# A change to a kernel

A Trainium2 kernel in Tile. Each change is traced through the code before it is run; then its result is given, and at the end why.

## The inputs

From the reference program:

~~~python
D_MODEL = 1024
BATCH = 1
SEQ = 1024
DEPTH = 2
GLA_HEADS = 4
GLA_DK = 32
GLA_DV = 64
GLA_RANK = 16
GLA_GATE_TEMP = 16.0
DIFF_HEADS = 4
DIFF_HD = 64
DIFF_DV = 2 * DIFF_HD
HGRN_HEADS = 4
HGRN_DK = 64
HGRN_DV = 64
CHUNK = 16
Q_BLOCK = 128
ROPE_THETA = 10000.0
EPS = 1e-6
F_FLOOR = 1e-30
GLA_W = GLA_HEADS * GLA_DV
DIFF_W = DIFF_HEADS * DIFF_DV
HGRN_W = HGRN_HEADS * HGRN_DV
MIX_W = GLA_W + DIFF_W + HGRN_W
IN_SIZES = (
    GLA_HEADS * GLA_DK, GLA_HEADS * GLA_DK, GLA_W, GLA_W, GLA_RANK, GLA_RANK,
    DIFF_HEADS * 2 * DIFF_HD, DIFF_HEADS * 2 * DIFF_HD, DIFF_W, DIFF_W,
    HGRN_HEADS * HGRN_DK, HGRN_HEADS * HGRN_DK, HGRN_HEADS * HGRN_DK, HGRN_W, HGRN_W,
)
IN_W = sum(IN_SIZES)
DEPTH_2 = 1
CHUNK_2 = 64
PLE_DIM = 256
D_MIX = D_MODEL
D_CONV = D_MIX // 2
D_LRU = D_MIX - D_CONV
CONV_HEADS = 8
LRU_HEADS = 8
LRU_HEAD_DIM = D_LRU // LRU_HEADS
CONV_WIDTH = 31
LRU_CONV_WIDTH = 4
LRU_C = 8.0
N_GROUPS = 4
EXPERTS_PER_GROUP = 8
TOP_K = 2
def setup_inputs(seed=0):
    out = dict(first_inputs(seed))
    for name, value in second_inputs(seed + 1).items():
        if name != "x":
            out[name + "_2"] = value
    return out
def setup_inputs(seed=0):
    import zlib
    import numpy as np
    out = dict(_drawn_inputs(seed))
    spreads = {}
    factors = {'conv_dw_b_2': 3.787,
     'conv_ln_g_2': 3.069,
     'conv_ln_b_2': 5.168,
     'lru_b_r_2': 46.23,
     'lru_b_i_2': 29.845,
     'b_group_2': 5.073,
     'b_expert_2': 5.536,
     'g_ple_2': 8.0,
     'g_ple_proj_2': 3.886}
    for name, (base, spread) in spreads.items():
        noise = np.random.default_rng([zlib.crc32(name.encode()), seed]).standard_normal(out[name].shape)
        drawn = base * np.exp(spread * noise) if base else spread * noise
        out[name] = __import__('jax').numpy.asarray(drawn.astype(out[name].dtype))
    for name, factor in factors.items():
        out[name] = (out[name] * factor).astype(out[name].dtype)
    return out
~~~

## The kernel

This version passes the check below. Parts that the changes do not touch are left out, as marked.

~~~python
import math
from contextlib import ExitStack, contextmanager, nullcontext
import numpy as np
import concourse.bass as bass
import concourse.tile as tile
from concourse import mybir
from concourse.bass import ds
from concourse._compat import with_exitstack
F32 = mybir.dt.float32
F32R = mybir.dt.float32r
I32 = mybir.dt.int32
BF16 = mybir.dt.bfloat16
U32 = mybir.dt.uint32
AF = mybir.ActivationFunctionType
OP = mybir.AluOpType
AX = mybir.AxisListType
PSUM = bass.MemoryType.PSUM
DRAM = bass.MemoryType.DRAM
S = 1024
D = 1024
EPS = 1e-6
DEPTH = 2
NE = 32
# ... lines 24 to 32 stand in the diff
NB = 2 * S // 128 + NE
ORDER = [q for d in range(DBL) for q in [d] + list(range(DBL + (NE - DBL) * d // DBL, DBL + (NE - DBL) * (d + 1) // DBL))]
def _chunks():
    r = np.arange
    gq, gk, gv, gg, ga, dq, dk, dv, dg, hq, zf, zb, hi, hg = (
        0, 128, 256, 512, 768, 800, 1312, 1824, 2336, 2848, 3104, 3360, 3616, 3872)
    def z(h):
        return np.concatenate([r(zf + 64 * h, zf + 64 * h + 64), r(zb + 64 * h, zb + 64 * h + 64)])
    c = [
        ("g0", r(gg, gg + 256)),
        ("g6", r(hg, hg + 256)),
        ("g2", r(dg, dg + 256)),
        ("g4", r(dg + 256, dg + 512)),
        ("z0", np.concatenate([z(0), z(1)])),
        ("hq", r(hq, hq + 256)),
        ("hi", r(hi, hi + 256)),
        ("z2", np.concatenate([z(2), z(3)])),
        ("gx", r(gq, gq + 256)),
        ("ga", r(ga, ga + 32)),
        ("gv", r(gv, gv + 256)),
        ("dq0", r(dq, dq + 256)),
# ... lines 54 to 68 left out
def _constants():
    cols = []
    def add(name, a):
        a = np.asarray(a, np.float32).reshape(128, -1)
        CONST[name] = (sum(x.shape[1] for x in cols), a.shape[1])
        cols.append(a)
    i = np.arange(128)
    s, t = i[:, None], i[None, :]
    add("ident", np.eye(128))
    add("ones", np.ones((128, 128)))
# ... lines 79 to 86 left out
    one = np.ones((128, 16))
# ... lines 88 to 102 left out
def _vectors(I):
    cols = []
    def add(name, a):
        a = np.asarray(a).reshape(128, -1)
        VEC[name] = (sum(x.shape[1] for x in cols), a.shape[1])
        cols.append(a)
    dup = lambda a: np.concatenate([a, a], 0)
    for l in range(DEPTH):
        bf, bb = I["gla_ba_fwd"][l].reshape(2, 64), I["gla_ba_bwd"][l].reshape(2, 64)
        add(f"ba{l}", np.concatenate([bf, bb], 1).T)
        add(f"lb{l}", dup(I["hgrn_lb_logits"][l].reshape(4, 64).T))
# ... lines 114 to 116 left out
    ch = lambda a: a.reshape(4, 128).T
# ... lines 118 to 132 left out
def pack(I):
# ... lines 134 to 139 left out
    a["wp"] = np.stack([np.concatenate([_kt(I["w_in"][l][:, c]).reshape(-1) for _, c in CHUNKS])
# ... lines 141 to 170 left out
def r32(ap):
    return ap.bitcast(F32)
# ... lines 173 to 175 left out
def kernel_body(ctx: ExitStack, tc: tile.TileContext, A: dict, out: bass.AP, upto=99, dbg=None):
    nc = tc.nc
    V, G, SC, T, SY = nc.vector, nc.gpsimd, nc.scalar, nc.tensor, nc.sync
# ... lines 179 to 185 left out
    cpf = front.enter_context(tc.tile_pool(name="cpf", bufs=1))
    dr = ctx.enter_context(tc.tile_pool(name="dr", bufs=1, space=DRAM))
    SC.preload_act_table_set("natural_log_exp_and_others")
    ident_t = cp.tile([128, 128], F32, name="ident")
# ... lines 190 to 192 left out
    def C(name, n=None):
        o, w = CONST[name]
        return cst[:, o - 128:o - 128 + w]
# ... lines 196 to 198 left out
    ident = ident_t
    epsb = cp.tile([128, 1], F32, name="epsb")
    V.memset(epsb, EPS)
# ... lines 202 to 206 left out
    nlam = cpf.tile([128, 2], F32, name="nlam")
    wdn = cpf.tile([128, 2], F32, name="wdn")
    xd = dr.tile([S, D], F32, name="xd")
    sgd = dr.tile([8, 128, S], F32, name="sgd")
    yd = dr.tile([128, 8, S], F32, name="yd")
# ... lines 212 to 223 left out
    ANY = (AF.Copy, AF.Identity, AF.Square, AF.Abs)
    in_set = {}
    @contextmanager
    def act_set(name, first=False):
        bb = nc.cur_bb.bb
        edge = lambda: mybir.DependencyInfo(mybir.DependencyClass.NoSync, mybir.DependencyReason.DATA)
        ins = SC.preload_act_table_set(name)
        if first:
            tc.keep_in_program_order(ins)
        else:
            for prev in in_set.pop(0):
                tc.add_manual_dep(ins.ins, prev, edge(), reason="act_set")
# ... lines 236 to 238 left out
        for i in users:
            tc.add_manual_dep(i, ins.ins.name, edge(), reason="act_set")
        in_set[0] = [i.name for i in users] + [ins.ins.name]
# ... lines 242 to 244 left out
        SY.dma_start(t, bass.AP(tensor=a.tensor, offset=a.offset + row * D, ap=[[0, 128], [1, D]]))
        return t
    def rstd_of(pool, ss, n, tag):
        v = pool.tile([128, 1], F32, tag=tag, name="rv")
        SC.activation(v, ss, AF.Ln, bias=epsb, scale=1.0 / n)
        SC.activation(v, v, AF.Exp, scale=-0.5)
        return v
    def norm_T(pool, ps, x, wb, i, keep=None, at=None):
        ss = pool.tile([128, 1], F32, tag="ss", name="ss")
        jk = keep if keep is not None else pool.tile([128, D], F32, tag="xn", name="jk")
        SC.activation(jk, x, AF.Square, accum_out=ss)
# ... lines 256 to 261 left out
    def split_T(ps, src, th, tl, i, n):
        for g in range(0, n, 4):
            p = ps.tile([128, 4, 128], F32, tag="mm", name="pT")
            for j in range(4):
                T.transpose(p[:, j, :], src[:, (g + j) * 128:(g + j + 1) * 128], ident)
# ... lines 267 to 269 left out
    def load_w(pool, src, k, w, eng=None, tag="w", parts=2, spool=None, stag="ws"):
        wh = pool.tile([128, k, w], F32R, tag=tag + "h", name="wh")
        wl = pool.tile([128, k, w], F32R, tag=tag + "l", name="wl")
        n = k // parts
        for i in range(parts):
            t = slice(i * n, (i + 1) * n)
            s_ = (spool or pool).tile([128, n, w], F32, tag=stag, name="ws")
# ... lines 277 to 280 left out
    def load_full(pool, spool, src):
        wh = pool.tile([128, 8, D], F32R, tag="fh", name="wfh", bufs=1)
        wl = pool.tile([128, 8, D], F32R, tag="fl", name="wfl", bufs=1)
        for cc in range(4):
            for i in range(2):
                sl = (slice(None), slice(i * 4, i * 4 + 4), slice(cc * 256, cc * 256 + 256))
                s_ = spool.tile([128, 4, 256], F32, tag="ws", name="ws")
# ... lines 288 to 292 left out
        T.matmul(ps, ah, bh, start=first, stop=False)
        T.matmul(ps, ah, bl, start=False, stop=False)
        T.matmul(ps, al, bh, start=False, stop=last)
    def feat(ps_pool, w, c0, m, half):
        wh, wl = w
# ... lines 298 to 302 left out
    def tokm(ps_pool, w, n, i, c0=0, at=None, tag="acc"):
        wh, wl = w
# ... lines 305 to 313 left out
        SC.activation(b, b, AF.Exp, scale=-1.0)
        SC.activation(b, b, AF.Ln, bias=1.0)
        SC.activation(b, b, AF.Exp, scale=-1.0)
# ... lines 317 to 319 left out
        V.tensor_tensor(b, b, x, op=OP.mult)
# ... lines 321 to 329 left out
    def banks(n):
        b = stack()
        return [b] + [b.enter_context(tc.tile_pool(name=f"{t}{n}", bufs=k, space=PSUM))
                      for t, k in (("pa", 3), ("pm", 3), ("po", 2))]
    wst = stack()
    wp = wst.enter_context(tc.tile_pool(name="w0", bufs=2))
    bk, pa, pm, po = banks(0)
    with tc.tile_pool(name="p0", bufs=2) as p0:
# ... lines 338 to 353 left out
    V.tensor_scalar(dl, dl, 1.0, None, op0=OP.add)
# ... lines 355 to 360 left out
    def scan_prep(sw, l, lg, Q, K, hgrn, fi, Qi, dst, j):
# ... lines 362 to 367 left out
            V.tensor_tensor_scan(c[:, t], C("ones"), lg[:, t], 0.0, op0=OP.mult, op1=OP.add)
        sm = sw.tile([128, 32], F32, tag="sm", name="sm")
# ... lines 370 to 405 left out
        SC.activation(e, d, AF.Exp, scale=sc)
        SC.activation(d, d, AF.Exp, scale=-sc)
# ... lines 408 to 412 left out
        X = lambda k: bc(ex[:, k, :nb, None], [128, nb, bl])
# ... lines 414 to 421 left out
    def scan_intra(sw, ps, o, hgrn, v, hv, j):
# ... lines 423 to 432 left out
        for hh in range(1 if hgrn else 2):
# ... lines 434 to 436 left out
            pf = ps.tile([128, 4, 128], F32, tag="mm", name="pf")
# ... lines 438 to 469 left out
    def finish(pool, ps, f, half, oT, sq, onesm, dstf, tag="mm", eng=V):
        t = slice(half * 512, half * 512 + 512)
        sg = pool.tile([128, 512], F32, tag="sg", name="sg", bufs=1)
        SY.dma_start(sg, sgd[f][:, t])
        G.tensor_tensor(oT, oT, sg, op=OP.mult)
        p = ps.tile([128, 512], F32, tag=tag, name="pN")
        T.matmul(p, onesm, sq, start=True, stop=True)
        SC.activation(sq, p, AF.Ln, bias=epsb)
        SC.activation(sq, sq, AF.Exp, scale=-0.5)
        eng.tensor_tensor(oT, oT, sq, op=OP.mult)
# ... lines 480 to 498 left out
    def general_scans(l):
        fl = nc.values_load(flagi[0:1, l:l + 1], min_val=0, max_val=1, skip_runtime_bounds_check_because="0 or 1")
        st = ExitStack()
        wp = st.enter_context(tc.tile_pool(name=f"xw{l}", bufs=1))
# ... lines 503 to 506 left out
        with tc.If(fl > 0):
# ... lines 508 to 518 left out
            for n in range(6):
# ... lines 520 to 551 left out
                ones = C("ones")[:, 0:2] if hgrn else C("hone")
                with tc.For_i(0, 64) as dv:
# ... lines 554 to 563 left out
                    s_ = t_("s")
# ... lines 565 to 574 left out
            for f in (0, 1, 6, 7):
                for j in range(2):
                    t = slice(j * 512, j * 512 + 512)
                    oT, sq = t_("v", (128, 512)), t_("z", (128, 512))
                    for hh in range(2):
                        src = osd[4 + f, :, hh, t] if f < 2 else osd[2 * (f - 6) + hh, :, 0, t]
                        SY.dma_start(oT[hh * 64:hh * 64 + 64], src)
                    SC.activation(sq, oT, AF.Square)
                    finish(gp, pm, f, j, oT, sq, C("b64"), lambda y, t: SY.dma_start(yd[:, f, t], y))
        st.close()
    def small_constants():
        lam = VC("lam")
        SC.activation(sp[:, 0], lam, AF.Abs)
        SC.activation(sp[:, 0], sp[:, 0], AF.Exp, scale=-1.0)
        SC.activation(sp[:, 0], sp[:, 0], AF.Ln, bias=1.0)
# ... lines 590 to 594 left out
        with tc.tile_pool(name="lq", bufs=1) as lqp:
# ... lines 596 to 599 left out
            for l in range(DEPTH):
                li = 0.8 - 0.6 * math.exp(-0.3 * l)
                for i in range(2):
                    V.scalar_tensor_tensor(lt_, lqs[:, l, 2 * i], 1.0, lqs[:, l, 2 * i + 1],
                                           op0=OP.mult, op1=OP.mult, accum_out=la[:, i:i + 1])
                SC.activation(la, la, AF.Exp)
                V.tensor_sub(nlam[:, l:l + 1], la[:, 1:2], la[:, 0:1])
                V.tensor_scalar(nlam[:, l:l + 1], nlam[:, l:l + 1], -li, None, op0=OP.add)
                V.tensor_scalar(wdn[:, l:l + 1], VC(f"dn{l}"), 1.0 - li, None, op0=OP.mult)
    for l in range(DEPTH):
        p1 = stack()
        st = p1.enter_context(tc.tile_pool(name=f"st{l}", bufs=2))
        sv = p1.enter_context(tc.tile_pool(name=f"sv{l}", bufs=1))
        sw = p1.enter_context(tc.tile_pool(name=f"sw{l}", bufs=1))
        def gates(f0):
            w = load_w(wp, wsrc(l, f"g{f0}"), 8, 256)
            wn = VC(f"gn{l}") if f0 == 0 else VC(f"hn{l}") if f0 == 6 else wdn[:, l:l + 1]
            for ff in range(2):
                for half in range(2):
                    p = feat(pa, w, ff * 128, 128, half)
                    g = sigm(st, p, [128, 512])
                    V.scalar_tensor_tensor(g, p, wn, g, op0=OP.mult, op1=OP.mult)
                    SY.dma_start(sgd[f0 + ff][:, half * 512:half * 512 + 512], g)
        def spill_q(p, n, half, scale):
            g = st.tile([128, 512], F32, tag="q", name="g")
            SC.activation(g, p, AF.Copy, scale=scale)
# ... lines 626 to 637 left out
        def hgrn_gate(h, zc, j):
            pz = sw.tile([128, 512], F32, tag="tmp", bufs=4, name="pz")
            SC.activation(pz, zc, AF.Exp, scale=-1.0, accum_out=far[:, 2, h * 2 + j:h * 2 + j + 1])
            SC.activation(zc, pz, AF.Ln, bias=1.0)
            SC.activation(zc, zc, AF.Exp, scale=-1.0)
            V.scalar_tensor_tensor(pz, pz, oml[:, l, h:h + 1], zc, op0=OP.mult, op1=OP.mult)
            lg = sw.tile([128, 512], F32, tag="tmp", bufs=4, name="lg")
            SC.activation(lg, zc, AF.Ln, bias=lbs[:, l, h:h + 1], scale=oml[:, l, h:h + 1])
            return lg, pz
        def scan_out(hgrn, f, parts, v, hvs):
            for half in range(2):
                oT = sw.tile([128, 512], F32, tag="oT", name="oT", bufs=1)
                sq = sw.tile([128, 512], F32, tag="sq", name="sq", bufs=1)
                p = po.tile([128, 4, 128], F32, tag="o", name="pO")
                for c in range(4):
                    n = half * 4 + c
                    if hgrn:
                        for hh, (As, s_, qi) in enumerate(parts):
                            q0 = hh * 64
                            T.matmul(p[q0:q0 + 64, c, :], v[:, n, hvs[hh]:hvs[hh] + 64], As[half][0][:, c, :],
                                     start=True, stop=False)
                            T.matmul(p[q0:q0 + 64, c, :], s_[:, n, :], qi[:, n * 128:(n + 1) * 128],
                                     start=False, stop=True)
                    else:
                        As, s_, qi = parts[0]
                        for hh in range(2):
                            q0 = hh * 64
                            T.matmul(p[q0:q0 + 64, c, :], v[:, n, hvs[hh]:hvs[hh] + 64], As[half][hh][:, c, :],
                                     start=True, stop=False)
                        T.matmul(p[:, c, :], s_[:, n, :], qi[:, n * 128:(n + 1) * 128], start=False, stop=True)
                pf = p.rearrange("p c t -> p (c t)")
                SC.activation(oT, pf, AF.Copy)
                SC.activation(sq, pf, AF.Square)
                finish(sw, pm, f, half, oT, sq, C("b64"), lambda y, t: SY.dma_start(yd[:, f, t], y))
        hiv = sv.tile([128, 8, 256], F32, tag="vv", name="hiv")
        def hgrn_pair(hp, zs):
            with tc.high_priority(AHEAD):
                Sp = sw.tile([128, 2, 8, 64], F32, tag="S", name="S")
                lgk = {}
                for hh in range(2):
                    h = 2 * hp + hh
                    qi = sw.tile([128, S], F32, tag="Qi", name="Qi", bufs=2)
                    g8 = sw.tile([128, 8], F32, tag="g8", name="g8", bufs=2)
                    U = sw.tile([128, 8, 64], F32, tag="U", name="U", bufs=1)
                    As = []
                    for j in range(2):
                        t = slice(j * 512, j * 512 + 512)
                        lg, kk = hgrn_gate(h, zs[hh * 2 + j], j)
                        Q = load_dup(h // 2, (h % 2) * 64, j, "Q")
                        o = scan_prep(sw, l, lg, Q, kk, True, h * 2 + j, qi[:, t], {"g": g8}, j)
                        a, pU = scan_intra(sw, pm, o, True, hiv, h * 64, j)
                        SC.activation(U[:, j * 4:j * 4 + 4, :], pU, AF.Copy)
                        As.append(a)
                    lgk[hh] = (As, scan_states(Sp[:, hh], U, g8), qi)
# ... lines 692 to 699 left out
        for i in range(8):
            p = tokm(pa, wi, 256, i)
            SC.activation(hiv[:, i, :], p[:, :256], AF.Copy)
# ... lines 703 to 716 left out
        for half in range(2):
            t = slice(half * 512, half * 512 + 512)
            p = feat(pa, wg, 0, 32, half)
            SC.activation(gaT[:, t], p[:32], AF.Copy)
        wv = load_w(wp, wsrc(l, "gv"), 8, 256)
        gvv = sv.tile([128, 8, 256], F32, tag="vv", name="gvv")
        for i in range(8):
            p = tokm(pa, wv, 256, i)
            SC.activation(gvv[:, i, :], p[:, :256], AF.Copy)
        with tc.high_priority(AHEAD):
            for tt in range(2):
                qi = sw.tile([128, S], F32, tag="Qi", name="Qi", bufs=2)
                g8 = sw.tile([128, 8], F32, tag="g8", name="g8", bufs=2)
                U = sw.tile([128, 8, 128], F32, tag="U", name="U", bufs=1)
                As = []
                for j in range(2):
                    t = slice(j * 512, j * 512 + 512)
                    p = pm.tile([128, 512], F32, tag="mm", name="pu")
                    T.matmul(p, wa_sb[:, l, tt, :], gaT[:, t], start=True, stop=True)
# ... lines 736 to 738 left out
                    SC.activation(au, p, AF.Abs, bias=ba)
                    V.tensor_scalar(mu, p, ba, 0.0, op0=OP.add, op1=OP.min)
                    SC.activation(au, au, AF.Exp, scale=-1.0)
                    SC.activation(au, au, AF.Ln, bias=1.0)
                    lg = sw.tile([128, 512], F32, tag="tmp", bufs=4, name="lg")
                    V.tensor_sub(lg, mu, au)
                    Q, K = load_dup(2, tt * 64, j, "Q"), load_dup(3, tt * 64, j, "K32")
                    o = scan_prep(sw, l, lg, Q, K, False, 8 + tt * 2 + j, qi[:, t], {"g": g8}, j)
                    a, pU = scan_intra(sw, pm, o, False, gvv, tt * 128, j)
                    for hh in range(2):
                        V.tensor_scalar(U[:, j * 4:j * 4 + 4, hh * 64:hh * 64 + 64], pU[:, :, hh * 64:hh * 64 + 64],
                                        C("hone")[:, hh:hh + 1], None, op0=OP.mult)
                    As.append(a)
                Sg = sw.tile([128, 8, 128], F32, tag="S", name="S")
                s_ = scan_states(Sg, U, g8)
                scan_out(False, tt, [(As, s_, qi)], gvv, [tt * 128, tt * 128 + 64])
# ... lines 755 to 758 left out
        def place(at, shape, dt, **kw):
            if at[1] in ("st", "sh"):
                kw["bufs"] = 2
            return at[0].tile(shape, dt, tag=at[1], name="pl", **kw)
        def rope(n, hp, i, w, acc, tr, at, eng=G):
# ... lines 764 to 771 left out
            eng.tensor_tensor(t1[:, 0::2], t1[:, 0::2], t2[:, 1::2], op=OP.subtract)
            eng.tensor_tensor(t1[:, 1::2], t1[:, 1::2], t2[:, 0::2], op=OP.add)
# ... lines 774 to 776 left out
            for hh in range(2):
                for ii in range(2):
                    T.transpose(pT[:, hh, ii * 128:ii * 128 + 128],
                                asm[0][:, ii, hh * 4:hh * 4 + 4].rearrange("p b d -> p (b d)"), ident)
            h = place(at[2], [128, 2, 256], F32)
            rope.last = SC.activation(h, pT, AF.Copy, scale=0.125 if n == 0 else 1.0)
# ... lines 783 to 785 left out
        def values(hp, i, w, acc, at):
            p = tokm(acc[0], w, 256, i, tag=acc[1])
            h = place(at[2], [128, 256], F32)
            SC.activation(h, p[:, :256], AF.Copy)
            SY.dma_start(dvd[2 * hp:2 * hp + 2, :, i * 128:i * 128 + 128].rearrange("h p c -> p h c"),
                         h.rearrange("p (h c) -> p h c", h=2))
        at1 = ((st, "q"), (st, "t2r"), (st, "sgb"))
        for n, nm in enumerate(("dq", "dk")):
            w = load_w(wp, wsrc(l, f"{nm}0"), 8, 256)
            for i in range(8):
                rope(n, 0, i, w, (pa, "acc"), (pa, "acc"), at1)
        w = load_w(wp, wsrc(l, "dv0"), 8, 256)
        for i in range(8):
            values(0, i, w, (pa, "acc"), at1)
        wq1 = load_w(wp, wsrc(l, "dq1"), 8, 256)
        if l == 0 and "sgd" in dbg:
            SY.dma_start(dbg["sgd"], sgd)
        p1.close()
        bk.close()
        general_scans(l)
        if upto < 2:
            return
        hst = stack()
        hp_ = hst.enter_context(tc.tile_pool(name=f"ah{l}", bufs=1))
        p2 = stack()
        aw = p2.enter_context(tc.tile_pool(name=f"aw{l}", bufs=2))
# ... lines 812 to 817 stand in the diff
            else:
                a = 2 if h == 2 else 6
                Q, K, v = r32(ATh[:, a:a + 2]), r32(ATl[:, a]), r32(ATl[:, a + 1])
            if h == 0:
                Q = Q.rearrange("p (c k) t -> p c (k t)", c=2)
                v = v.rearrange("p k t -> p (k t)")
            else:
                K = K.rearrange("p (c t) -> p c t", c=2)
            loads = []
            for d_ in range(2):
                rows = slice(d_ * 64, d_ * 64 + 64)
                loads.append(lambda rows=rows: SY.dma_start(Q[rows], qd[h]))
# ... lines 830 to 896 stand in the diff
            def step(n, i):
                if n not in got:
                    got[n] = load_w(wp, wsrc(l, ("dq1", "dk1", "dv1")[n]), 8, 256)
                if n < 2:
                    rope(n, 1, i, got[n], (tp, "t"), (tp, "t"), at2, V if n == 0 and i < 4 else G)
                else:
                    values(1, i, got[n], (tp, "t"), at2)
                if i == 2 and n < 2:
                    with tc.issue_after(rope.last.ins):
                        got[n + 1] = load_w(wp, wsrc(l, ("dq1", "dk1", "dv1")[n + 1]), 8, 256)
            return [lambda n=n, i=i: step(n, i) for n in range(3) for i in range(8)]
        wo = {}
        def wo_load(cc):
            tags = {2: ("QS", "KH"), 3: ("KL", "v")}.get(cc, ("wh", "wl"))
            wh, wl = ((wp if cc < 2 else hp_).tile([128, 8, 256], F32R, tag=t, name="wo") for t in tags)
            wo[cc] = (wh, wl)
# ... lines 913 to 922 stand in the diff
        def next_loads(h):
            l_ = ops[h + 1]["loads"] if h + 1 in ops else []
            return [l_.pop(0) for _ in range(min(PER, len(l_)))]
        ops = {0: head_prep(0)}
# ... lines 927 to 933 stand in the diff
            else:
# ... lines 935 to 950 stand in the diff
        p3 = stack()
        yp = p3.enter_context(tc.tile_pool(name=f"oy{l}", bufs=1))
        xp = p3.enter_context(tc.tile_pool(name=f"ox{l}", bufs=2))
        bk, pa, pm, po = banks(l + 1)
        wpost = row_bc(yp, 2 + l, "wpost")
        wnext = row_bc(yp, 1 if l == 0 else 4, "wnext")
        def projected(i):
            r0 = slice(i * 128, (i + 1) * 128)
            jk = xp.tile([128, 512], mybir.dt.bfloat16, tag="jk", name="jk", bufs=1)
            ss = xp.tile([128, 2], F32, tag="ss2", name="ss")
            for j, t in enumerate(("st", "sh")):
                ym = hp_.tile([128, 4, 128], F32, tag=t, name="ym", bufs=2)
                f = slice(4 * j, 4 * j + 4)
                SY.dma_start(ym, yd[:, f, r0])
                SC.activation(ATh[:, f, r0], ym, AF.Copy)
                V.tensor_tensor(ATl[:, f, r0], ym, r32(ATh[:, f, r0]), op=OP.subtract)
            ps = []
            for c in range(2):
                p = po.tile([128, 512], F32, tag="o", name="pK") if c else pa.tile([128, 512], F32, tag="acc", name="pK")
                for n in range(2):
                    wh, wl = wo[2 * c + n]
                    for k in range(8):
                        mm3(p[:, n * 256:n * 256 + 256], ATh[:, k, r0], ATl[:, k, r0], wh[:, k, :], wl[:, k, :],
                            k == 0, k == 7)
                SC.activation(jk, p, AF.Square, accum_out=ss[:, c:c + 1])
                ps.append(p)
            return i, ss, ps
        def normed(i, ss, ps):
            r0 = slice(i * 128, (i + 1) * 128)
# ... lines 980 to 987 left out
            G.tensor_tensor(x, x, y, op=OP.add)
# ... lines 989 to 992 left out
        late = projected(0)
        for i in range(8):
            now = projected(i + 1) if i < 7 else None
            normed(*late)
            late = now
# ... lines 998 to 1001 left out
    def half(j):
        return slice(j * 512, j * 512 + 512)
# ... lines 1004 to 1008 left out
    bt = bst.enter_context(tc.tile_pool(name="bt", bufs=1))
# ... lines 1010 to 1022 left out
    def conv_tile(f):
        w = load_w(wp, A["w2in"][f], 8, 256, G)
        u = shifted("u")
        for j in range(2):
            us = u[:, 32 + j * 512:544 + j * 512]
            SC.activation(us, feat(pa, w, 0, 128, j), AF.Copy)
            sg = bt.tile([128, 512], F32, tag="sg", name="sgc", bufs=2)
            SC.activation(sg, feat(pa, w, 128, 128, j), AF.Sigmoid)
            G.tensor_tensor(us, us, sg, op=OP.mult)
        for t in (half(0), half(1)) if f == 0 else (slice(0, S),):
            y, at = Y[f][:, t], lambda k: u[:, 2 + k + t.start:2 + k + t.stop]
            SC.activation(y, at(0), AF.Identity, scale=cw[:, f, 0:1], bias=VC("cb")[:, f:f + 1])
# ... lines 1035 to 1037 left out
        SC.activation(z, u[:, 32:32 + S], AF.Copy, scale=cw[:, f, 30:31])
        for k in range(31 - POOL_TAPS, 30):
            q = bt.tile([128, S], F32, tag="tap", name="tap", bufs=2)
            SC.activation(q, u[:, 2 + k:2 + k + S], AF.Copy, scale=cw[:, f, k:k + 1])
            G.tensor_tensor(z, z, q, op=OP.add)
        V.tensor_tensor(Y[f], Y[f], z, op=OP.add)
    def lru_gates(f, behind=None):
        w = load_w(wp, A["w2in"][4 + f], 8, 256, G)
        u = shifted("ul")
        ge = L[f]
        for j in range(2):
            SC.activation(u[:, 32 + j * 512:544 + j * 512], feat(pa, w, 0, 128, j), AF.Copy)
        for j in range(2):
            with tc.issue_after(behind.ins) if behind else nullcontext():
# ... lines 1052 to 1054 left out
            SC.activation(gx, p, AF.Copy)
            SC.activation(g, p, AF.Square)
            V.tensor_scalar(g, g, 0.044715, 1.0, op0=OP.mult, op1=OP.add)
            G.tensor_tensor(g, g, gx, op=OP.mult)
            SC.activation(g, g, AF.Sigmoid, scale=2.0 * math.sqrt(2.0 / math.pi))
            G.tensor_tensor(gx, gx, g, op=OP.mult)
        uu = bt.tile([128, 32 + S], F32, tag="u", name="uu", bufs=4)[:, :S]
        SC.activation(uu, u[:, 29:29 + S], AF.Identity, scale=lw[:, f, 0:1], bias=VC("lcb")[:, f:f + 1])
# ... lines 1063 to 1066 left out
        for j in range(2):
            t = half(j)
            p = pm.tile([128, 512], F32, tag="mm", name="pr")
            T.matmul(p, lwri[:, 0, f, :], uu[:, t], start=True, stop=True)
            SC.activation(r_[:, t], p, AF.Sigmoid, bias=VC("br")[:, f:f + 1])
            p = pm.tile([128, 512], F32, tag="mm", name="pi")
            T.matmul(p, lwri[:, 1, f, :], uu[:, t], start=True, stop=True)
            ig = bt.tile([128, 512], F32, tag="g", name="ig", bufs=2)
            SC.activation(ig, p, AF.Sigmoid, bias=VC("bi")[:, f:f + 1])
            G.tensor_tensor(uu[:, t], uu[:, t], ig, op=OP.mult)
        SC.activation(m, r_, AF.Tanh, scale=sp[:, 1, f:f + 1])
        return r_, m, uu
    def lru_scan(f, r_, m, uu, eng):
        return list(lru_parts(f, r_, m, uu, eng))
    def lru_parts(f, r_, m, uu, eng):
        a2 = bt.tile([128, S], F32, tag="tap", name="a2", bufs=2)
        yield SC.activation(a2, r_, AF.Exp, scale=sp[:, 3, f:f + 1])
        V.scalar_tensor_tensor(m, a2, 1.0, m, op0=OP.add, op1=OP.mult)
        yield SC.activation(r_, r_, AF.Exp, scale=sp[:, 2, f:f + 1])
        yield SC.activation(m, m, AF.Ln, scale=2.0 ** 40, bias=cns[:, 1:2])
        yield SC.activation(m, m, AF.Exp, scale=0.5, bias=cns[:, 0:1])
        eng.tensor_tensor(uu, uu, m, op=OP.mult)
        V.tensor_tensor_scan(uu, r_, uu, 0.0, op0=OP.mult, op1=OP.add)
        eng.tensor_tensor(L[f], L[f], uu, op=OP.mult)
    def conv_stats():
        pmu, pvar = ([po.tile([128, 512], F32, tag="o", name=n) for j in range(2)] for n in ("pmu", "pvar"))
        for j in range(2):
            for f in range(4):
                T.matmul(pmu[j], C("ones"), Y[f][:, half(j)], start=f == 0, stop=f == 3)
        for j in range(2):
            for f in range(4):
                y = Y[f][:, half(j)]
                V.scalar_tensor_tensor(y, pmu[j], -1.0 / 512, y, op0=OP.mult, op1=OP.add)
                sq = bt.tile([128, 512], F32, tag="sg", name="sq", bufs=2)
                SC.activation(sq, y, AF.Square)
                conv_stats.last = T.matmul(pvar[j], C("ones"), sq, start=f == 0, stop=f == 3)
        return pvar
    def conv_norm(ps):
        for j in range(2):
            rs = bt.tile([128, 512], F32, tag="sg", name="rsl", bufs=2)
            SC.activation(rs, ps[j], AF.Ln, bias=epsb, scale=1.0 / 512)
            SC.activation(rs, rs, AF.Exp, scale=-0.5)
            for f in range(4):
                V.tensor_tensor(Y[f][:, half(j)], Y[f][:, half(j)], rs, op=OP.mult)
    def conv_silu():
        for f in range(4):
            g, b = VC("lng")[:, f:f + 1], VC("lnb")[:, f:f + 1]
            for j in range(2):
                y = Y[f][:, half(j)]
                sg = bt.tile([128, 512], F32, tag="sg", name="sgl", bufs=2)
                SC.activation(sg, y, AF.Sigmoid, scale=g, bias=b)
                V.tensor_scalar(y, y, g, b, op0=OP.mult, op1=OP.add)
                V.tensor_tensor(y, y, sg, op=OP.mult)
    def split_y(f):
# ... lines 1121 to 1123 left out
        else:
            SC.activation(ATh[:, f, :], y, AF.Copy)
        (V if f % 2 else G).tensor_tensor(ATl[:, f, :], y, r32(ATh[:, f, :]), op=OP.subtract)
    with act_set("sigmoid_and_others", True):
        for f in range(4):
            conv_tile(f)
        with tc.high_priority(LRU_AHEAD):
            ops = [lru_gates(0), lru_gates(1)]
    with tc.high_priority(2 * LRU_AHEAD):
        stats = conv_stats()
    with act_set(EXPLN):
        with tc.high_priority(LRU_AHEAD):
            for f in range(2):
                lru_scan(f, *ops[f], G)
        with tc.high_priority(2 * LRU_AHEAD):
            conv_norm(stats)
    with act_set("sigmoid_and_others"):
        with tc.high_priority(LRU_AHEAD // 3):
            ops = [lru_gates(2), lru_gates(3, conv_stats.last)]
# ... lines 1143 to 1145 left out
    two = [lru_parts(f + 2, *ops[f], V) for f in range(2)]
# ... lines 1147 to 1165 left out
    rings = [xw.enter_context(tc.tile_pool(name="raw", bufs=4, side="right"))]
    turn = [0]
    def raw():
        j = turn[0] % 10
        turn[0] += 1
# ... lines 1171 to 1173 left out
    def raw_r(shape):
        j = turn[0] % 10
        turn[0] += 1
        return rings[j >= 4].tile(shape, F32R, tag="raw", name="raw_r")
    pTh, pTl = raw_r([128, 8, 2, 128]), raw_r([128, 8, 2, 128])
    def ple_T(i):
        p = pm.tile([128, 2, 128], F32, tag="mm", name="ppT")
        for k in range(2):
            T.transpose(p[:, k, :], p_raw[:, i, k * 128:(k + 1) * 128], ident)
        SC.activation(pTh[:, i], p, AF.Copy)
        V.tensor_sub(pTl[:, i], p, r32(pTh[:, i]))
    b2 = stack()
    xp = b2.enter_context(tc.tile_pool(name="cx", bufs=2))
# ... lines 1187 to 1191 left out
        load_x.last = SY.dma_start(x, xd[i * 128:(i + 1) * 128, :])
# ... lines 1193 to 1197 left out
        SY.dma_start(rbb, bass.AP(tensor=A["rb"].tensor, offset=A["rb"].offset, ap=[[0, 128], [1, 36]]))
# ... lines 1199 to 1204 left out
    def half_product(i, c):
# ... lines 1206 to 1209 left out
        for k in range(8):
            for n in range(2):
                wh, wl = wch[2 * c + n]
# ... lines 1213 to 1242 left out
    late = projected(0)
    for i in range(8):
        now = projected(i + 1) if i < 7 else None
        routed(*late)
        late = now
# ... lines 1248 to 1260 left out
    r2 = ctx.enter_context(tc.tile_pool(name="r2", bufs=1))
# ... lines 1262 to 1271 left out
    run = r2.tile([128, 256], F32, name="run")
# ... lines 1273 to 1281 left out
    def slots(pool, ps, blk, pos, nb, dst, tags=("ohp", "ohb", "val", "tok"), **vb):
        ohp = []
        for n in range(2):
            ohp.append(pool.tile([128, 8, 128], BF16, tag=tags[0], name="ohp", bufs=2))
# ... lines 1286 to 1303 left out
        ins = V.tensor_scalar(dst[:, 0], t[:, 1], 0.0, None, op0=OP.max)
# ... lines 1305 to 1308 left out
    ew = ews.enter_context(tc.tile_pool(name="ew", bufs=2))
    rings.append(xw.enter_context(tc.tile_pool(name="raw2", bufs=6, side="right")))
    ewx = xw.enter_context(tc.tile_pool(name="ewx", bufs=3, side="right"))
    first = []
    def first_weights(n):
        src = A[n][0].rearrange("(k p) f -> p k f", p=128)
        for c in range(2):
            s_ = raw()
# ... lines 1317 to 1320 left out
    eps = stack()
    ept = eps.enter_context(tc.tile_pool(name="ept", bufs=2, space=PSUM))
    whs = [xw.enter_context(tc.tile_pool(name="ewh", bufs=2, side="right"))]
    wturn = [0]
    def split(s_, eng):
        j = wturn[0] % 4
        wturn[0] += 1
        w = whs[j >= 2].tile([128, 2, 4, 512], F32R, tag="w", name="ews")
        SC.activation(w[:, 0], s_, AF.Copy)
        eng.tensor_tensor(w[:, 1], s_, r32(w[:, 0]), op=OP.subtract)
        return w[:, 0], w[:, 1]
    with tc.tile_pool(name="rw", bufs=1) as rw, tc.tile_pool(name="rp", bufs=1, space=PSUM) as rp, \
            tc.tile_pool(name="pp", bufs=4, space=PSUM) as pp:
# ... lines 1334 to 1340 left out
        before = t_("before", [128, 128])
# ... lines 1342 to 1349 left out
        V.tensor_reduce(gm, gl, axis=AX.X, op=OP.max)
        ge = t_("ge", [128, 8, 4])
        V.tensor_tensor(ge, gl, bc(gm, [128, 8, 4]), op=OP.subtract)
        SC.activation(ge, ge, AF.Exp)
        gs = t_("gs", [128, 8, 1])
        V.tensor_reduce(gs, ge, axis=AX.X, op=OP.add)
# ... lines 1356 to 1366 left out
        V.tensor_reduce(gm, ge, axis=AX.X, op=OP.max)
# ... lines 1368 to 1374 left out
        V.tensor_reduce(em, es, axis=AX.X, op=OP.max)
        ee = t_("ee", [128, 8, 8])
        V.tensor_tensor(ee, es, bc(em, [128, 8, 8]), op=OP.subtract)
# ... lines 1378 to 1388 left out
        V.tensor_tensor(both, oh[0], oh[1], op=OP.add)
# ... lines 1390 to 1401 left out
        V.scalar_tensor_tensor(key, cnt, 32.0, e32, op0=OP.mult, op1=OP.subtract)
        V.memset(key[:, 0:1], 1e6)
        sq = t_("sqm", [128, 32, 32])
        V.tensor_tensor(sq, bc(key[:, None, :], [128, 32, 32]), bc(key[:, :, None], [128, 32, 32]), op=OP.is_gt)
        rnk = t_("rnk", [128, 32])
        V.tensor_reduce(rnk, sq, axis=AX.X, op=OP.add)
        off = t_("off", [128, 32])
        V.scalar_tensor_tensor(off, rnk, float(DBL), rnk, op0=OP.min, op1=OP.add)
# ... lines 1410 to 1416 left out
        V.tensor_scalar(no, place, 128.0, None, op0=OP.is_ge)
        V.scalar_tensor_tensor(pos, no, -128.0, place, op0=OP.mult, op1=OP.add)
        V.tensor_tensor(blk, first_blk, no, op=OP.add)
        nok = t_("nok", [128, 2, 8])
        V.tensor_scalar(nok, first_blk, 2.0 * DBL, None, op0=OP.is_ge)
        V.tensor_tensor(nok, nok, no, op=OP.mult)
        V.tensor_scalar(no, pos, 128.0, None, op0=OP.is_ge)
        V.tensor_tensor(nok, nok, no, op=OP.max)
# ... lines 1425 to 1444 left out
        V.tensor_tensor(den, pr[0], pr[1], op=OP.add)
        V.reciprocal(den, den)
        V.tensor_tensor(den, den, gs, op=OP.mult)
# ... lines 1448 to 1450 left out
        for c in range(2):
            wh = ew.tile([128, 2, 512], F32R, tag="xh", name="wpleh", bufs=3)
            wl = ew.tile([128, 2, 512], F32R, tag="xl", name="wplel", bufs=3)
# ... lines 1454 to 1478 left out
        SC.activation(ess, ess, AF.Exp, scale=-0.5)
# ... lines 1480 to 1486 left out
    whs.append(xw.enter_context(tc.tile_pool(name="ewh2", bufs=2, side="right")))
    eph = eps.enter_context(tc.tile_pool(name="eph", bufs=4, space=PSUM))
    epy = eps.enter_context(tc.tile_pool(name="epy", bufs=2, space=PSUM))
    def rows_T(src, n, th, tl, m):
        for g in range(0, m, 4):
# ... lines 1492 to 1494 left out
            last = (SC.activation(th[:, g:g + 4, :n], p[:, :, :n], AF.Copy),
# ... lines 1496 to 1499 left out
        G.indirect_dma_start(out=xb[:n], out_offset=None, in_=hfd,
                             in_offset=bass.IndirectOffsetOnAxis(ap=idx, axis=0))
        return xb
    class Expert:
        def __init__(self, e, blocks):
            self.e, self.blocks = e, blocks
        def load(self, name):
            src = A[name][ds(self.e, 1)].rearrange("o (k p) f -> p (o k) f", p=128)
            r = []
            for c in range(2):
                s_ = raw()
# ... lines 1511 to 1520 left out
        def product(self, raws):
            ps = [eph.tile([128, 512], F32, tag="h", name="h") for _ in self.blocks]
            for c in range(2):
                wh, wl = raws[c] if isinstance(raws[c], tuple) else split(raws[c], V)
# ... lines 1525 to 1538 left out
        def down(self, raws):
            Y2 = []
            for (xb, n, dst), hs in zip(self.blocks, self.hs):
# ... lines 1542 to 1544 left out
                Y2.append((hh, hl, ew.tile([128, D], F32, tag="ys", name="ys")))
            for c in range(2):
                wh, wl = split(raws[c], G if c else V)
# ... lines 1548 to 1555 left out
    def ranked(q):
        b = q + min(q, DBL)
        rows = [128, 128] if q < DBL else [ROOM[q]]
# ... lines 1559 to 1571 left out
    for j, q in enumerate(ORDER):
        x.gate(x.load("w3") if j else w3)
        late = x
# ... lines 1575 to 1592 left out
        V.tensor_tensor_scan(pe_, one, nb_, 0.0, op0=OP.mult, op1=OP.add)
# ... lines 1594 to 1599 left out
        V.tensor_scalar(bei, be, 31.0, None, op0=OP.min)
        V.tensor_tensor(pe_, pe_, nb_, op=OP.subtract)
# ... lines 1602 to 1634 left out
    xp = fin.enter_context(tc.tile_pool(name="fx", bufs=2))
# ... lines 1636 to 1664 left out
    def gated(i, x, et, xh, xl):
        last = i == 7
        s2 = xp.tile([128, 4], F32, tag="s2", name="s2")
        for q in range(4):
            if q % 2 == 0 or last:
                p = pa.tile([128, 512], F32, tag="acc", name="pG")
            wh, wl = w[q]
# ... lines 1672 to 1674 left out
            if q % 2 or last:
                n = 256 if last else 512
                t = slice(q * 256 + 256 - n, q * 256 + 256)
                sg = sigm(xp, p[:, :n], [128, n])
# ... lines 1679 to 1695 left out
    with act_set(EXPLN, True):
        now = combined(0, *begin)
# ... lines 1698 to 1707 left out
def kernel(**inputs):
# ... lines 1709 to 1717 left out
    for i, (shape, dtype) in enumerate(_OUTS):
        dt = mybir.dt.from_np(np.dtype(dtype))
        outs.append(nc.dram_tensor(f"out_{i}_dram", shape, dt, kind="ExternalOutput").ap())
# ... lines 1721 to 1724 left out
~~~

## The check

Each version is built for the chip and then run in the instruction-level simulator with its race detector on. The run must end, and the outputs must be finite and agree with the reference within bounds. A version can fail by a data race, a semaphore race, a deadlock, NaN or inf, wrong values, a read of memory that it has not written, or a refusal by the build. The simulator fills memory that was never written with NaN and refuses most reads of bytes that still belong to an earlier tile. Tile gives a tile its slot at its first write; tiles of one tag take their slots in the order in which the code first writes them, while other ready work may be reordered; a deadlock over slots is found when the kernel is built.

## Change 1, to the kernel above

~~~diff
--- before.py
+++ after.py
@@ -24,9 +24,9 @@
 ROOM = [256] * 6 + [128] * 7 + [96] * 7 + [64] * 12
 DBL = ROOM.count(256)
 AHEAD = 600
-Q_PER_TILE = 8
-PRELOAD = (3, 2, 2)
-PER = 2
+Q_PER_TILE = 5
+PRELOAD = (5, 2, 2)
+PER = 3
 LRU_AHEAD = 300
 POOL_TAPS = 6
 FAR = 36.0
@@ -812,6 +812,8 @@
         sc_ = p2.enter_context(tc.tile_pool(name=f"as{l}", bufs=2, space=PSUM))
         tp = p2.enter_context(tc.tile_pool(name=f"at{l}", bufs=3, space=PSUM))
         op_ = p2.enter_context(tc.tile_pool(name=f"ao{l}", bufs=1, space=PSUM))
+        identeps = aw.tile([128, 128], F32, name="identeps", bufs=1)
+        V.tensor_scalar(identeps, ident, EPS, None, op0=OP.mult)
         def head_prep(h):
             if h == 0:
                 Q, K, v = (hp_.tile([128, n, 512], F32, tag=t, name=t) for t, n in (("QS", 4), ("KH", 2), ("v", 2)))
@@ -830,67 +832,102 @@
                 loads.append(lambda rows=rows, d_=d_: SY.dma_start(K[rows], kd[h, :, :, d_ * 512:d_ * 512 + 512]))
             loads.append(lambda: SY.dma_start(v, dvd[h]))
             return {"h": h, "ops": (Q, K, v.rearrange("p (k d) -> p k d", k=8)), "loads": loads}
-        def scores(st, i):
+        turn = {}
+        def put(eng, *calls):
+            for f in calls:
+                with tc.issue_after(turn[eng].ins) if eng in turn else nullcontext():
+                    turn[eng] = f()
+        def scores(q, c):
+            st, i, sm = q["st"], q["i"], q["sm"]
             Q, K = st["ops"][:2]
-            sm = aw.tile([128, 8], F32, tag="sm", name="sm", bufs=3)
-            e = []
-            for c in range(2):
-                p = sc_.tile([128, 2, 512], F32, tag="s", name="pS")
-                for kc in range(2):
-                    rows = slice(kc * 64, kc * 64 + 64)
-                    scores.last = T.matmul(p[:, kc, :], Q[rows, c, i * 128:(i + 1) * 128], K[rows, c, :],
-                                           start=True, stop=True)
-                pf = p.rearrange("p a b -> p (a b)")
-                V.tensor_reduce(sm[:, c:c + 1], pf, axis=AX.X, op=OP.max, negate=True)
-                ec = aw.tile([128, S], F32, tag=f"e{c}", name=f"e{c}", bufs=3)
-                SC.activation(ec, pf, AF.Exp, bias=sm[:, c:c + 1], accum_out=sm[:, 2 + c:3 + c])
-                e.append(ec)
-            return i, e, sm
-        def combine(st, i, e, sm):
-            qh, qi, qp = i // 4, i % 4, i // 2
+            p = sc_.tile([128, 2, 512], F32, tag="s", name="pS")
+            for kc in range(2):
+                rows = slice(kc * 64, kc * 64 + 64)
+                put("pe", lambda: T.matmul(p[:, kc, :], Q[rows, c, i * 128:(i + 1) * 128], K[rows, c, :],
+                                           start=True, stop=True))
+            pf = p.rearrange("p a b -> p (a b)")
+            put("dve", lambda: V.tensor_reduce(sm[:, c:c + 1], pf, axis=AX.X, op=OP.max, negate=True))
+            ec = aw.tile([128, S], F32, tag=f"e{c}", name=f"e{c}", bufs=3)
+            put("act", lambda: SC.activation(ec, pf, AF.Exp, bias=sm[:, c:c + 1], accum_out=sm[:, 2 + c:3 + c]))
+            q["e"].append(ec)
+        def combine(q):
+            st, sm, e = q["st"], q["sm"], q["e"]
+            qi = q["i"] % 4
             if qi == 0:
-                st["eps"] = aw.tile([128, 4], F32, tag="eps", name="eps", bufs=2)
+                st["dg"] = aw.tile([128, 4, 128], F32, tag="dg", name="dg", bufs=2)
+            put("dve",
+                lambda: V.reciprocal(sm[:, 4:5], sm[:, 3:4]),
+                lambda: V.scalar_tensor_tensor(sm[:, 5:6], sm[:, 4:5], nlam[:, l:l + 1], sm[:, 2:3], op0=OP.mult,
+                                               op1=OP.mult),
+                lambda: V.scalar_tensor_tensor(e[0], e[1], sm[:, 5:6], e[0], op0=OP.mult, op1=OP.add),
+                lambda: V.tensor_scalar(st["dg"][:, qi], identeps, sm[:, 2:3], sm[:, 2:3], op0=OP.mult, op1=OP.mult))
+        def turned(q, g):
+            st, i, e = q["st"], q["i"], q["e"]
+            if i % 2 == 0:
+                st["w"] = st.get("w", [])[:2 * g] if g else []
+                st["w"].append(aw.tile([128, 4, 256], F32, tag="wT", name="wT", bufs=4))
+            p = tp.tile([128, 4, 128], F32, tag="t", name="pW")
+            for j in range(4):
+                kt = g * 4 + j
+                put("pe", lambda: T.transpose(p[:, j, :], e[0][:, kt * 128:(kt + 1) * 128], ident))
+            w = st["w"][g]
+            put("act", lambda: SC.activation(w[:, :, (i % 2) * 128:(i % 2) * 128 + 128], p, AF.Copy))
+            q["w"] = st["w"]
+        def weighted(q):
+            st, qp = q["st"], q["i"] // 2
+            if qp % 2 == 0:
                 st["pO"] = op_.tile([128, 512], F32, tag="o", name="pO")
-            if i % 2 == 0:
-                st["w"] = []
-            V.tensor_scalar(st["eps"][:, qi:qi + 1], sm[:, 2:3], sm[:, 2:3], EPS, op0=OP.mult, op1=OP.mult)
-            V.reciprocal(sm[:, 4:5], sm[:, 3:4])
-            V.scalar_tensor_tensor(sm[:, 5:6], sm[:, 4:5], nlam[:, l:l + 1], sm[:, 2:3], op0=OP.mult, op1=OP.mult)
-            V.scalar_tensor_tensor(e[0], e[1], sm[:, 5:6], e[0], op0=OP.mult, op1=OP.add)
-            for g in range(2):
-                if i % 2 == 0:
-                    st["w"].append(aw.tile([128, 4, 256], F32, tag="wT", name="wT", bufs=4))
-                p = tp.tile([128, 4, 128], F32, tag="t", name="pW")
-                for j in range(4):
-                    kt = g * 4 + j
-                    T.transpose(p[:, j, :], e[0][:, kt * 128:(kt + 1) * 128], ident)
-                st["wT"] = SC.activation(st["w"][g][:, :, (i % 2) * 128:(i % 2) * 128 + 128], p, AF.Copy)
-            if i % 2 == 0:
-                return
-            v = st["ops"][2]
+            pO, v, w = st["pO"], st["ops"][2], q["w"]
             cs = slice((qp % 2) * 256, (qp % 2) * 256 + 256)
             for kt in range(8):
-                T.matmul(st["pO"][:, cs], v[:, kt, :], st["w"][kt // 4][:, kt % 4, :], start=kt == 0, stop=kt == 7)
-            if qi < 3:
-                return
-            t = slice(qh * 512, qh * 512 + 512)
-            f = 2 + st["h"]
-            oT = aw.tile([128, 512], F32, tag="oT", name="oT", bufs=1)
-            sq = aw.tile([128, 512], F32, tag="sq", name="sq", bufs=1)
+                put("pe", lambda: T.matmul(pO[:, cs], v[:, kt, :], w[kt // 4][:, kt % 4, :], start=kt == 0,
+                                           stop=kt == 7))
+            q["pO"] = pO
+        def squared(q):
+            oT = q["oT"] = aw.tile([128, 512], F32, tag="oT", name="oT", bufs=1)
+            sq = q["sq"] = aw.tile([128, 512], F32, tag="sq", name="sq", bufs=1)
             sg = aw.tile([128, 512], F32, tag="sg", name="sg", bufs=1)
-            SY.dma_start(sg, sgd[f][:, t])
-            SC.activation(oT, st["pO"], AF.Copy)
-            SC.activation(sq, st["pO"], AF.Square, scale=128 ** -0.5)
-            p = tp.tile([128, 512], F32, tag="t", name="pN")
-            for n in range(4):
-                c = slice(n * 128, n * 128 + 128)
-                V.scalar_tensor_tensor(sq[:, c], ident, st["eps"][:, n:n + 1], sq[:, c], op0=OP.mult, op1=OP.add)
-            T.matmul(p, C("ones"), sq, start=True, stop=True)
+            qh = q["i"] // 4
+            SY.dma_start(sg, sgd[2 + q["st"]["h"]][:, qh * 512:qh * 512 + 512])
+            put("act",
+                lambda: SC.activation(sq, q["pO"], AF.Square, scale=128 ** -0.5),
+                lambda: SC.activation(oT, q["pO"], AF.Copy))
+            dg = q["st"]["dg"]
+            G.tensor_tensor(sq, sq, dg.rearrange("p n q -> p (n q)"), op=OP.add)
             G.tensor_tensor(oT, oT, sg, op=OP.mult)
-            SC.activation(sq, p, AF.Ln)
-            SC.activation(sq, sq, AF.Exp, scale=-0.5)
-            V.tensor_tensor(oT, oT, sq, op=OP.mult)
-            SY.dma_start(yd[:, f, t], oT)
+        def summed(q):
+            p = q["pN"] = tp.tile([128, 512], F32, tag="t", name="pN")
+            put("pe", lambda: T.matmul(p, C("ones"), q["sq"], start=True, stop=True))
+        def headnorm(q):
+            sq, oT, qh = q["sq"], q["oT"], q["i"] // 4
+            put("act",
+                lambda: SC.activation(sq, q["pN"], AF.Ln),
+                lambda: SC.activation(sq, sq, AF.Exp, scale=-0.5))
+            G.tensor_tensor(oT, oT, sq, op=OP.mult)
+            SY.dma_start(yd[:, 2 + q["st"]["h"], qh * 512:qh * 512 + 512], oT)
+        def period(now, qs):
+            def back(n):
+                return qs[-1 - n] if len(qs) > n else None
+            qs.append(now)
+            b1, b2, b3, b4, b5 = (back(n) for n in range(1, 6))
+            if b4 and b4["i"] % 4 == 3:
+                squared(b4)
+            if b5 and b5["i"] % 4 == 3:
+                summed(b5)
+            if now:
+                scores(now, 0)
+            if b1:
+                combine(b1)
+            if b2:
+                turned(b2, 0)
+            if now:
+                scores(now, 1)
+            if b2:
+                turned(b2, 1)
+            if b3 and b3["i"] % 2 == 1:
+                weighted(b3)
+            if b5 and b5["i"] % 4 == 3:
+                headnorm(b5)
         def other_projections():
             got = {0: wq1}
             at2 = ((hp_, "st"), (aw, "sg"), (hp_, "sh"))
@@ -913,10 +950,16 @@
             def part(i):
                 s_ = wp.tile([128, 2, 256], F32, tag="ws", name="wos")
                 SY.dma_start(s_, A["wo"][l][cc][:, i * 2:i * 2 + 2])
-                (SC.copy if i % 2 else V.tensor_copy)(wh[:, i * 2:i * 2 + 2], s_)
-                G.tensor_tensor(wl[:, i * 2:i * 2 + 2], s_, r32(wh[:, i * 2:i * 2 + 2]), op=OP.subtract)
+                def split():
+                    put("dve", lambda: V.tensor_copy(wh[:, i * 2:i * 2 + 2], s_))
+                    G.tensor_tensor(wl[:, i * 2:i * 2 + 2], s_, r32(wh[:, i * 2:i * 2 + 2]), op=OP.subtract)
+                splits.append(split)
             return [lambda i=i: part(i) for i in range(4)]
+        splits = []
         def run(n):
+            for f in splits[:]:
+                splits.remove(f)
+                f()
             for _ in range(n):
                 if steps:
                     steps.pop(0)()
@@ -927,7 +970,7 @@
         for load in ops[0]["loads"]:
             load()
         proj = other_projections()
-        late = None
+        qs = []
         for h in range(4):
             if h == 0:
                 steps = proj
@@ -935,16 +978,16 @@
                 steps = wo_load(2) + wo_load(3) if h == 1 else wo_load(h - 2)
             per = Q_PER_TILE if h == 0 else 1
             for i in range(8):
-                now = (ops[h],) + scores(ops[h], i)
-                if late:
-                    combine(*late)
-                late = now
+                period({"st": ops[h], "i": i, "e": [],
+                        "sm": aw.tile([128, 8], F32, tag="sm", name="sm", bufs=4)}, qs)
                 if h < 3 and i == PRELOAD[h]:
                     ops[h + 1] = head_prep(h + 1)
                 for load in next_loads(h):
                     load()
                 run(per)
-        combine(*late)
+        for _ in range(5):
+            period(None, qs)
+            run(0)
         p2.close()
         if upto < 3:
             return
~~~

### Trace

1. The diff, hunk by hunk.
 - Constants: `Q_PER_TILE` 8 to 5, `PRELOAD` (3,2,2) to (5,2,2), `PER` 2 to 3.
 - `identeps`: a new [128,128] tile in `aw`, bufs=1, written by VectorE from `ident`.
 - `put`/`turn`: same-engine NoSync chains through `tc.issue_after`.
 - `scores`, `combine`, `turned`, `weighted`, `squared`, `summed`, `headnorm`: the old pair split into stages over PSUM tags "s" (2 tiles of 2 banks), "t" (3) and "o" (1), and SBUF tags e0/e1 (3), wT (4), dg (2, new), sm (now 4), oT/sq/sg (1). `period` runs them with `qs[-1-n]` as the tile from n periods ago.
 - `wo_load`: the split of each weight part is deferred through `splits` to the next `run`.
 - Main loop: `period` replaces scores/combine, and five draining periods follow.

2. Constants. Do the projections still finish before their operands are overwritten? There are 3 x 8 = 24 steps; 5 per tile gives 25 by the `run` of i=4. `head_prep(1)` comes at i=5, after that, and takes `ATh[:, 6:8]` and rows 6 and 7 of `ATl`. The five loads go out as 3 at i=5 and 2 at i=6, before head 1 starts. Head 3 reuses head 1's region at period 18 (h=2, i=2). The last reader of head 1's `v` is `weighted` of tile 15, which is b3 in period 18, and `period` is called before `head_prep(3)`. The order closes this.

3. `identeps`: `V.tensor_scalar(identeps, ident, EPS, None, op0=OP.mult)` writes all of it before any `combine`. It is SBUF to SBUF with an immediate, which is legal. In `combine`, the two pointer scalars of the dg write are both fp32 `sm[:, 2:3]`; the Trainium skill's scalar-operand section asks only that two such scalars share a dtype.

4. `put`: do deferred lambdas capture stale loop variables? Each is called inside `put` before the loop moves on, so `kc`, `j` and `kt` hold their current values. The edges run from a later traced instruction to an earlier one on the same engine, so the chain by itself makes no cycle. `turn` is rebound to `[0]` much later, after the last `put`.

5. PSUM slots. "s": each tile is written by two matmuls, then read by the reduce and the Exp before the next is written; two slots suffice. "t": in a period with `summed`, pN is live over two pW tiles; three slots, and each pW is copied at once. "o": tile i=1 opens pO at period 4, i=3 fills its right half at period 6, `squared` reads it at period 7, and i=5 opens the next at period 8. No first write precedes the previous holder's last read.

6. SBUF slots. e0 of tile n is last read by `turned` in period n+2, and the fourth e0 is written in period n+3: three slots hold. sm lives two periods of four slots. wT: pair k is written in periods 2k+2 and 2k+3 and read by `weighted` in period 2k+4, after pair k+1's first write; that needs four and has four.

7. `st["w"]` is replaced when an even tile is turned, before the preceding odd tile is weighted. Is the wrong list then read? `q["w"] = st["w"]` stored the list on the tile itself, and `turned` makes a new list with `[]` or a slice. At period 6, tile 3 uses its own two tiles although tile 4 was turned that period. `pO` is likewise saved by `q["pO"] = pO`.

8. The same question for dg. The write side, `combine`:
 `if qi == 0: st["dg"] = aw.tile(...)`, then `V.tensor_scalar(st["dg"][:, qi], ...)`. The read side, `squared`: `dg = q["st"]["dg"]`. No copy is kept on `q`.
 Head 0 by hand, with period number equal to tile number:
 - Periods 1 to 4: `combine` of tiles 0 to 3 fills slices 0 to 3 of the first dg tile, A.
 - Period 5: b1 is tile 4, qi=0, so `st["dg"]` becomes a second tile, B, and slice 0 is written.
 - Period 6: b1 is tile 5; B slice 1 is written.
 - Period 7: b4 is tile 3 and `b4["i"] % 4 == 3`, so `squared` runs first in the period. It fetches `st["dg"]`, which is B. `combine` of tile 6 follows later in this same period, and tile 7 in period 8.
 So `G.tensor_tensor(sq, sq, dg.rearrange("p n q -> p (n q)"), op=OP.add)` reads all 512 columns of B when only 0 to 255 have a writer before it.

9. Could something else have filled columns 256 to 511 of B? Tile orders the read after earlier traced writers only; the writes of slices 2 and 3 are traced after it and wait for the read instead. B is the second of two slots of tag dg and the first tile to use that slot, so no earlier dg holds it. A cannot stand in, since it is another tile with its own slot. These bytes are unwritten, or belong to whatever `p1` pool lay there before.

10. The other half: tile 7 of head 0 is squared in period 11, when `st` still names head 0 and B has all four slices from periods 5 to 8. That half is right. Each head's first half repeats the fault of step 8.

11. Remaining places. `part` defers its split to the next `run`, which executes `splits` before starting the next DMA, so one "ws" tile is pending at most. Head 0's `v` is last read in period 10 and wo(3) first writes that tag at h=1, i=5, period 13. The five draining periods reach `headnorm` of tile 31 (b5 in period 36), and `run(0)` empties `splits`. GpSimd's new adds touch only SBUF. The `aw` growth is about 4.5 KiB less the old eps tiles; the pool's total cannot be formed from the printed lines.

12. Forecast: slots, chains, preloads and deferred splits all close. The dg lookup in `squared` does not: at period 7 of head 0 it certainly reads half a tile that nothing has written, on any schedule, since program order fixes the dependency. The read itself comes before any NaN could travel to an output, so it should be reported as a read of unwritten or foreign memory; finite wrong values would be only a secondary possibility.

Verdict before the run: it reads memory that it has not written, or goes out of bounds (chance of passing: 3 in 100).

### Result

The version read memory that it had not written, or went out of bounds.

~~~text
RuntimeError: Attempt to read data for sbuf tensor dg_6250 (id: 667) accessed memory that's potentially conflicting with
  - ki_3021 (line 427, id: 387)
~~~

## Trying a fix

Step 8 already found this: the refused read of dg_6250 (id 667) is the lookup in squared, and ki_3021 (id 387, line 427) is the earlier tile under its unwritten columns, as step 9 allowed. The repair must bind each dg tile to the query tiles that filled it.

~~~diff
--- before.py
+++ after.py
@@ -856,4 +856,5 @@
             if qi == 0:
                 st["dg"] = aw.tile([128, 4, 128], F32, tag="dg", name="dg", bufs=2)
+            q["dg"] = st["dg"]
             put("dve",
                 lambda: V.reciprocal(sm[:, 4:5], sm[:, 3:4]),
@@ -893,5 +894,5 @@
                 lambda: SC.activation(sq, q["pO"], AF.Square, scale=128 ** -0.5),
                 lambda: SC.activation(oT, q["pO"], AF.Copy))
-            dg = q["st"]["dg"]
+            dg = q["dg"]
             G.tensor_tensor(sq, sq, dg.rearrange("p n q -> p (n q)"), op=OP.add)
             G.tensor_tensor(oT, oT, sg, op=OP.mult)
~~~

Tile 3 now keeps the dg filled in periods 1 to 4 and reads it in period 7. The next dg is first written in period 5 and the third in period 9, so at most two are live and the two slots suffice. No space or instruction is added. The pO and w handles are already saved per tile. What remains is a fault that the early stop hid, in the deferred splits or left-out lines, which looks unlikely. Chance of passing: 92 in 100.

The patched version passed the check.

The pass confirms that saving the dg handle on each query tile is enough, and that the deferred splits, chains and drain hid no second fault under this check; the patched version was not run on a chip. The patch cures the fault: `squared` now depends on the four writes meant for it. It adds no ordering edge by hand and gives up no stage or overlap of the change. The printed code shows no other place to mend.

## Why change 1 failed

The deciding rule is the one stated with the check: most reads of bytes that still belong to an earlier tile are refused. Tile orders a read after the writers traced before it, so writes traced later cannot supply it. In the starting kernel `st["eps"]` was read in the same `combine` call that filled its last column, so no later tile could replace it first.

By the code a chip would be harmed too: tokens of each head's first half would be normalised with the later tiles' epsilon terms and leftover bytes. Not run.

The trace in hindsight. The forecast was right. Step 8 decided it, by following `st["dg"]` from period 5 to the read in period 7. One side remark is idle: step 11 says "`run(0)` empties `splits`", but the call finds nothing to do. For h = 3 `wo_load(1)` gives four parts, started at i = 0 to 3, and the last split runs at i = 4. The result settles the either/or of step 9: the bytes belonged to an earlier tile. The pass of the patched version bears out steps 5 to 7, which closed the other slots and the saved `w` and `pO`, and step 10, by which each head's second half was right. It also shows that the space total, which step 11 could not form, fits.

To carry over. When a straight-line routine is split into pipelined stages, check for each field of shared state whether an earlier stage rebinds it for a newer item before the late stage reads it; here `w` and `pO` were saved per item and `dg` was not.
